# A change to a kernel

A Trainium2 kernel in raw Bass. Each change is traced through the code before it is run; then its result is given, and at the end why.

## The inputs

From the reference program:

~~~python
D_MODEL = 1024
BATCH = 1
SEQ = 512
DEPTH = 2
GRID_W = 64
CTX_LEN = 256
HEAD_DIM = 64
NA_HEADS = 8
NA_WIN_H = 8
NA_WIN_W = 16
GQA_Q_HEADS = 8
GQA_KV_HEADS = 2
GQA_REP = GQA_Q_HEADS // GQA_KV_HEADS
NA_WIDTH = NA_HEADS * HEAD_DIM
GQA_Q_WIDTH = GQA_Q_HEADS * HEAD_DIM
GQA_KV_WIDTH = GQA_KV_HEADS * HEAD_DIM
IN_SIZES = (NA_WIDTH, NA_WIDTH, NA_WIDTH, GQA_Q_WIDTH, GQA_KV_WIDTH, GQA_KV_WIDTH, D_MODEL, D_MODEL)
IN_COLS = sum(IN_SIZES)
IN_SPLITS = tuple(int(v) for v in np.cumsum(IN_SIZES)[:-1])
D_FF = -(-(8 * D_MODEL) // (3 * 256)) * 256
Q_BLOCK = 128
ROPE_THETA = 10000.0
EPS = 1e-6
SCALE = HEAD_DIM ** -0.5
DEPTH_2 = 1
CHUNK = 64
PLE_DIM = 256
D_MIX = D_MODEL
D_CONV = D_MIX // 2
D_LRU = D_MIX - D_CONV
CONV_HEADS = 8
LRU_HEADS = 8
LRU_HEAD_DIM = D_LRU // LRU_HEADS
CONV_WIDTH = 31
LRU_CONV_WIDTH = 4
LRU_C = 8.0
N_GROUPS = 4
EXPERTS_PER_GROUP = 8
N_EXPERTS = N_GROUPS * EXPERTS_PER_GROUP
TOP_K = 2
D_EXPERT = D_MODEL // 2
ROUTE_BLOCK = 128
def setup_inputs(seed=0):
    out = dict(first_inputs(seed))
    for name, value in second_inputs(seed + 1).items():
        if name != "x":
            out[name + "_2"] = value
    return out
def setup_inputs(seed=0):
    import zlib
    import numpy as np
    out = dict(_drawn_inputs(seed))
    spreads = {}
    factors = {'norm1': 4.526,
     'na_rpb': 4.149,
     'q_gain': 8.0,
     'k_gain': 8.0,
     'conv_dw_b_2': 2.967,
     'conv_ln_b_2': 3.854,
     'lru_b_r_2': 8.0,
     'lru_b_i_2': 13.361,
     'b_group_2': 4.986,
     'b_expert_2': 5.378,
     'g_ple_2': 7.754,
     'g_ple_proj_2': 2.884}
    for name, (base, spread) in spreads.items():
        noise = np.random.default_rng([zlib.crc32(name.encode()), seed]).standard_normal(out[name].shape)
        drawn = base * np.exp(spread * noise) if base else spread * noise
        out[name] = __import__('jax').numpy.asarray(drawn.astype(out[name].dtype))
    for name, factor in factors.items():
        out[name] = (out[name] * factor).astype(out[name].dtype)
    return out
~~~

## The kernel

This version passes the check below. Parts that the changes do not touch are left out, as marked.

~~~python
import concourse.bass as bass
from concourse import mybir
from contextlib import ExitStack
import numpy as np
P = 128
D = 1024
KD = D // P
NL, NC = 512, 256
T = NL + NC
LAYERS = 2
FF = 2816
KF = FF // P
# ... lines 13 to 53 left out
_v = 0
def _vec(name, n):
    global _v
    VEC[name] = _v
    _v += n
_vec("c2", 16)
for _l in range(LAYERS):
    for _name, _count in [("norm1", 8), ("norm2", 8), ("b_mod", 48), ("q_gain", 1), ("k_gain", 1)]:
        _vec(f"{_name}{_l}", _count)
_vec("final_norm", 8)
for _name, _count in [("g_mix", 8), ("conv_w", 124), ("conv_b", 4), ("ln_g", 4), ("ln_b", 4), ("lru_w", 16),
                      ("lru_b", 4), ("b_r", 4), ("b_i", 4), ("lam", 4), ("g_ffn", 8), ("g_ple", 8),
                      ("g_proj", 8), ("g_final", 8)]:
    _vec(_name, _count)
NV = _v
CST = {"ident": 0, "ones": 128, "blk": 256, "rot": 384, "cos": 512, "sin": 1024, "namask": 1536, "iota": 1600,
       "tri": 1664, "one": 1792, "eidx": 1920, "fold": 1956}
NCST = 1956 + 2
def attention_units(l):
    return [(na, t, qb, half) for na in (True, False) for t in range(4)
            for qb in range(6 if l == 0 else 4) for half in range(2)]
TAPS, LTAPS = 31, 4
SHORT_AT, RECURRENCE_AT = 12, 27
PE_CONV = (3,)
NG4, NE = 4, 32
CAP = 64
PAIRS = NE // 2
NR = NG4 + NE
def build(nc, stream, vecs, consts, xT, ctxT, rpb, experts, router, router_b, lru_w, w_ple, pT, w_gate, out):
    fp32 = mybir.dt.float32
    f32r = mybir.dt.float32r
    ALU = mybir.AluOpType
    ACT = mybir.ActivationFunctionType
    AX = mybir.AxisListType
    ds = bass.ds
    es = ExitStack()
    with es:
        def sb(name, shape):
            return es.enter_context(nc.sbuf_tensor(name, shape, fp32))
        def sem(name):
            return es.enter_context(nc.semaphore(name))
        rows = nc.dram_tensor("bias_rows", (LAYERS * 120, GRID, 128), fp32, kind="Internal").ap()
        rows_in = sem("bias_rows_copied")
        X = sb("X", [P, KD, T])
        def at(name, first, size, dtype=fp32):
            with ExitStack() as place:
                if first:
                    place.enter_context(nc.sbuf_tensor(f"below_{name}", [P, first], fp32))
                return place.enter_context(nc.sbuf_tensor(name, [P, size], dtype))
        B0 = 16384
        ring = at("ring", 0, RING * SLOT).rearrange("p (r n) -> p r n", n=SLOT)
        h_parts = at("h_parts", 4096, 2 * KD * T, f32r)
        B = at("first_block", B0, 26112)
        BR = at("half_slots", B0 + 22016, 4 * D, f32r)
        y_parts = at("y_parts", B0 + 9216, 2 * KD * T, f32r)
        kn_low, kg_low = at("na_k_lower", B0, 4 * T, f32r), at("gqa_k_lower", B0 + 9216, T, f32r)
        g_parts = at("hidden_parts", B0 + 4608, 2 * KH * T, f32r)
        scr = at("scratch", 0, 8192)
        h_plain = at("h_plain", 8192, KD * T)
        UW = at("second_block", 14336, 28160)
        half_slots2 = at("half_slots2", 4096, 4 * D, f32r)
        h2_parts = at("h2_parts", 14336 + 10384, 2 * KD * NL, f32r)
        mix_up, mix_low = at("mixed_upper", 14336, KD * NL, f32r), at("mixed_lower", 14336 + 8336, KD * NL, f32r)
        m_parts = at("expert_parts", 8192, KD * T, f32r)
# ... lines 118 to 124 stand in the diff
        cst = sb("cst", [P, NCST])
        sc2 = sb("sc2", [P, KD, 32])
        mrow = sb("mod_rows", [P, 256])
        mod = sb("mod", [P, LAYERS * 48, 2])
        amod = sb("amod", [P, LAYERS * 2, KD, 2])
        inv = sb("inverse_sums", [P, 2, P])
        small = sb("small", [P, 4, 8])
        qg8 = sb("qg8", [P, LAYERS])
        epsc = sb("epsc", [P, 1])
        q_parts = es.enter_context(nc.sbuf_tensor("q_parts", [P, 4, P], f32r))
        rms = sb("rms", [P, 6])
        def view(t, at, *shape):
            n = int(np.prod(shape))
            ap = t[:, at:at + n]
            return ap.rearrange("p (a b) -> p a b", b=shape[-1]) if len(shape) == 2 else ap
        HS = [view(h_parts, i * KD * T, KD, T) for i in range(2)]
        SR = [view(BR, i * 2 * D, 2, D) for i in range(2)]
        KU = view(BR, 0, 5, T)
        KL = [view(kn_low, 0, 4, T)[:, t, :] for t in range(4)] + [kg_low[:, :]]
        KNA, Y = view(B, 0, 4, T), view(B, 3072, 8, T)
        QNA, QG = view(B, 3072, 4, T), view(B, 6144, 4, T)
        KG = view(B, 9216, 1, T)
        V = view(B, 9984, 6, 640)
        RAWH, SQH, NGH, CGH = (view(B, 13824 + i * 1536, 2, T) for i in range(4))
        PB = view(B, 13824, 3, T)
        PT = view(B, 13824 + 3 * T, 3, T)
        BIAS = view(B, 13824 + 6 * T, 4, 14 * GRID)
        YS2 = [view(y_parts, i * KD * T, KD, T) for i in range(2)]
        M = Y
        MS2 = YS2
        RAW, SQ, CG = view(B, 0, 2, T), view(B, 1536, 2, T), view(B, 3072, 2, T)
        NG = SQ
        TM = view(B, 4608, 4, T)
        GS = [view(g_parts, i * KH * T, KH, T) for i in range(2)]
        RAW2, NG2, CG2 = view(UW, 19968, 2, T), view(UW, 24576, 2, T), view(UW, 26112, 2, T)
        H = view(h_plain, 0, KD, T)
        SR2 = [view(half_slots2, i * 2 * D, 2, D) for i in range(2)]
        H2 = [view(h2_parts, i * KD * NL, KD, NL) for i in range(2)]
        MIX = [view(mix_up, 0, KD, NL), view(mix_low, 0, KD, NL)]
        ps = [es.enter_context(nc.psum_tensor(f"ps{i}", [P, 1024], fp32)) for i in range(4)]
        ident = cst[:, 0:128]
        onesm = cst[:, CST["ones"]:CST["ones"] + P]
        ones1 = cst[:, CST["one"]:CST["one"] + P]
        tri = cst[:, CST["tri"]:CST["tri"] + P]
        blk = cst[:, CST["blk"]:CST["blk"] + P]
        rot = cst[:, CST["rot"]:CST["rot"] + P]
        cosT = cst[:, CST["cos"]:CST["cos"] + NL]
        sinT = cst[:, CST["sin"]:CST["sin"] + NL]
        fold = cst[:, CST["fold"]:CST["fold"] + 2]
        namask = cst[:, CST["namask"]:CST["namask"] + GRID]
        def vcol(name, i=0, n=1):
            return vec[:, VEC[name] + i:VEC[name] + i + n]
        loaded = [sem(f"slot{r}_loaded") for r in range(RING)]
        steps = sem("steps_done")
        evac = {"A": sem("scalar_evacuated"), "V": sem("vector_evacuated")}
        inputs = sem("inputs_loaded")
        x_loaded = sem("x_loaded")
        silu_done = sem("silu_done")
        mod_ready = sem("mod_ready")
        x_upd = sem("x_updated")
        squared = sem("squared")
        summed = sem("squares_summed")
        ms_ready = sem("mean_square_ready")
        spread = sem("rstd_spread")
# ... lines 189 to 235 left out
        XG = view(scr, 0, KD, 2 * CAP)
        SEL, SELG, SELT, GH = (scr[:, 1024 + 512 * i:1536 + 512 * i] for i in range(4))
        GT = view(scr, 3072, 4, 2 * CAP)
        mp = m_parts.rearrange("p (a b) -> p a b", b=T)
        PICK = mp[:, 0, 0:NL]
        YP = [mp[:, 2 + 2 * i:4 + 2 * i, 0:NL] for i in range(2)]
# ... lines 242 to 274 left out
        r_mask, r_pos, r_ok = sem("route_mask"), sem("route_positions"), sem("route_ready")
# ... lines 276 to 279 left out
        m_w, m_pick = sem("slot_weights_ready"), sem("picks_ready")
        m_xg, m_xga, m_xgv = sem("tokens_gathered"), sem("gathered_kept_a"), sem("gathered_kept_v")
        m_act, m_g, m_gt, m_gk = sem("expert_silu"), sem("expert_hidden"), sem("hidden_turned"), sem("hidden_kept")
        m_ysa, m_ysv = sem("expert_out_kept_a"), sem("expert_out_kept_v")
        m_sc, m_add = sem("scattered"), sem("added_to_x")
# ... lines 285 to 294 left out
        NGS = {n: NG if n < 5 else NG2 for n in range(9)}
        CGS = {n: CG if n < 5 else CG2 for n in range(9)}
# ... lines 297 to 313 left out
        def _(sp):
# ... lines 315 to 324 left out
            def load_phase(n0, count):
# ... lines 326 to 328 left out
                if rounds > 0:
                    with sp.Fori(1, 1 + rounds) as i:
# ... lines 331 to 354 left out
            sp.wait_ge(r_ok, 1)
            total = sp.value_load(total_i[0:1, 0:1], min_val=PAIRS, max_val=PAIRS * (NL // CAP))
            with sp.Fori(1, total) as i:
                j = i % PAIRS
# ... lines 359 to 361 left out
            sp.wait_ge(m_steps, 12 * total)
            for q in range(4):
                sp.dma_start(MR[:, q, :], w_gate[q]).then_inc(pg_in, 16)
            for k in range(KD):
                sp.wait_ge(x_upd, 17 + k)
                sp.dma_start(out[k * P:(k + 1) * P, :], X[:, k, 0:NL]).then_inc(xo, 16)
            sp.wait_ge(xo, 16 * KD)
        @block.tensor
        def _(pe):
# ... lines 371 to 432 left out
            for l in range(LAYERS):
# ... lines 434 to 558 left out
                with pe.Fori(1, 4) as i:
# ... lines 560 to 565 left out
                for hf in range(2):
# ... lines 567 to 572 left out
                    with pe.Fori(0, (KH - 3) // 2) as i:
# ... lines 574 to 584 left out
                    with pe.Fori(1, 4) as i:
# ... lines 586 to 593 left out
            def convolve(n):
                t = PE_CONV[n]
                pe.wait_ge(evac["V"], evacuated("V", s0 + 2 * t + 1))
                for d in range(TAPS):
                    c = n * TAPS + d
                    pe.wait_ge(diag, c + 1)
                    nc.tensor.matmul(ps[n][:, 0:NL], DG[:, c % NDG, :], UC[:, t, d:d + NL], start=d == 0,
                                     stop=d == TAPS - 1).then_inc(conv_p, 1)
            pe.wait_ge(evac["A"], evacuated("A", s0 + 15))
            pe.wait_ge(wb_in, 16 * 16)
            for j in range(8):
                t, g = j // 2, j % 2
                if g == 0:
                    pe.wait_ge(lconv, t + 1)
                if j >= 4:
                    pe.wait_ge(gact, j - 3)
                bank = ps[2 + (j % 4) // 2][:, 512 * (j % 2):512 * (j % 2) + 512]
                nc.tensor.matmul(bank, WB[:, g, t, :], XR[:, t, :], start=True, stop=True).then_inc(gpe, 1)
            for n in range(len(PE_CONV)):
                convolve(n)
            pe.wait_ge(gact, 8)
            pe.wait_ge(conv_k, 4)
            for t in range(4):
                last = nc.tensor.matmul(ps[2][:, 0:NL], onesm, CV[:, t, :], start=t == 0, stop=t == 3)
            last.then_inc(lnm, 1)
            for t in range(4):
                pe.wait_ge(lns, t + 1)
                last = nc.tensor.matmul(ps[3][:, 0:NL], onesm, TH[:, t, :], start=t == 0, stop=t == 3)
            last.then_inc(lnv, 1)
            s0 = 2 * SLOT0[2, "w_out2"]
            pe.wait_ge(ylru, 4)
            for j in range(8):
                s = s0 + j
                if j >= 2:
                    wait_half(s)
                product(s, MIX, NL, ready=(lambda k: pe.wait_ge(mix_lo, k + 1)) if j == 0 else None)
            spread_sum(6, NL)
            pe.wait_ge(r_in, 32)
            pe.wait_ge(lnr, 1)
            pe.wait_ge(h2, 16)
            for c in range(4):
                for k in range(KD):
                    last = nc.tensor.matmul(ps[3][:, c * 64:c * 64 + NR], H[:, k, c * P:(c + 1) * P], WR[:, k, :],
                                            start=k == 0, stop=k == KD - 1)
            last.then_inc(rl, 1)
            for c in range(3):
                if c < 2:
                    wait_half(2 * N_STREAM + c)
                for k in range(KD):
                    last = nc.tensor.transpose(ps[c][:, k * P:(k + 1) * P], H[:, k, c * P:(c + 1) * P], ident)
                last.then_inc(ht, 1)
            pe.wait_ge(htk_a, 1)
            pe.wait_ge(htk_v, 1)
            for k in range(KD):
                last = nc.tensor.transpose(ps[0][:, k * P:(k + 1) * P], H[:, k, 3 * P:4 * P], ident)
            last.then_inc(ht, 1)
            pe.wait_ge(r_mask, 1)
            for c in range(4):
                for b in range(c + 1):
                    nc.tensor.matmul(ps[3][:, c * 32:(c + 1) * 32], tri if b == c else ones1, SEL[:, b * 32:(b + 1) * 32],
                                     start=b == 0, stop=b == c)
            for b in range(4):
                last = nc.tensor.matmul(ps[3][:, 128:160], ones1, SEL[:, b * 32:(b + 1) * 32], start=b == 0, stop=b == 3)
            last.then_inc(r_pos, 1)
# ... lines 658 to 664 stand in the diff
                        last = nc.tensor.matmul(ps[0][:, k * P:(k + 1) * P], htok(c, k), SEL[:, c * P:(c + 1) * P],
                                                start=c == 0, stop=c == 3)
                last.then_inc(m_xg, 1)
            def turn_selection():
                for c in range(4):
                    last = nc.tensor.transpose(ps[3][:, c * P:(c + 1) * P], SELG[:, c * P:(c + 1) * P], ident)
                last.then_inc(m_selt, 1)
            pe.wait_ge(m_sel, 1)
# ... lines 673 to 679 stand in the diff
                    for kk in range(2):
                        q = 4 * w13 + 2 * kk
                        pe.wait_ge(m_load[q], 16 * i + 16)
                        pe.wait_ge(m_load[q + 1], 16 * i + 16)
                        for k in range(4):
                            for x in range(2):
                                w = MR[:, q + x, k * 512:(k + 1) * 512]
                                last = nc.tensor.matmul(ps[1][CAP * x:CAP * x + CAP, 512 * w13:512 * w13 + 512],
# ... lines 688 to 693 stand in the diff
                pe.wait_ge(m_g, i + 1)
                for k in range(4):
                    last = nc.tensor.transpose(ps[3][:, 512 + k * P:640 + k * P], GH[:, k * P:(k + 1) * P], ident)
                last.then_inc(m_gt, 1)
                pe.wait_ge(m_gk, i + 1)
                for kk in range(2):
                    q = 8 + 2 * kk
                    pe.wait_ge(m_load[q], 16 * i + 16)
                    pe.wait_ge(m_load[q + 1], 16 * i + 16)
                    for k in range(2):
                        for n in range(2):
                            for x in range(2):
                                w = MR[:, q + x, k * D + 512 * n:k * D + 512 * n + 512]
                                last = nc.tensor.matmul(ps[2][CAP * x:CAP * x + CAP, 512 * n:512 * n + 512],
                                                        GT[:, 2 * kk + k, x * CAP:(x + 1) * CAP], w,
                                                        start=kk == 0 and k == 0, stop=kk == 1 and k == 1)
# ... lines 710 to 727 stand in the diff
                if m >= 2:
                    pe.wait_ge(e_sq, m - 1)
                for k in range(2):
                    last = nc.tensor.matmul(ps[m % 2][:, 0:NL], WP[:, k, m * P:(m + 1) * P], PTT[:, k, :],
                                            start=k == 0, stop=k == 1)
                last.then_inc(e_pe, 1)
            spread_sum(7, NL)
            for m in range(KD):
                pe.wait_ge(e_sq, m + 1)
                last = nc.tensor.matmul(ps[3][:, 0:NL], onesm, EQ[:, m, :], start=m == 0, stop=m == KD - 1)
            last.then_inc(e_ms, 1)
            for m in range(KD):
                if m % 2 == 0:
                    pe.wait_ge(pg_in, 64)
                if m >= 2:
                    pe.wait_ge(pg_a, m - 1)
                w = MR[:, m // 2, :].rearrange("p (k n) -> p k n", n=256)
                for k in range(KD):
                    if m == 0:
                        pe.wait_ge(h2, 17 + k)
                    last = nc.tensor.matmul(ps[m % 2][:, 0:NL], w[:, k, (m % 2) * P:(m % 2 + 1) * P], H[:, k, 0:NL],
                                            start=k == 0, stop=k == KD - 1)
                last.then_inc(pg_pe, 1)
            spread_sum(8, NL)
        @block.scalar
        def _(act):
            act.dma_start(vec[:, :], vecs).then_inc(inputs, 16)
            act.dma_start(cst[:, :], consts).then_inc(inputs, 16)
            for k in range(KD):
                act.dma_start(X[:, k, 0:NL], xT[k * P:(k + 1) * P, :]).then_inc(x_loaded, 16)
                act.dma_start(X[:, k, NL:T], ctxT[k * P:(k + 1) * P, :]).then_inc(x_loaded, 16)
            act.wait_ge(inputs, 32)
            act.wait_ge(sc_zero, 1)
            act.activation(sc2[:, :, 0:2], vcol("c2", 0, 16).rearrange("p (k n) -> p k n", n=2), ACT.Silu)\
               .then_inc(silu_done, 1)
            def keep_mod(n):
                act.wait_ge(steps, 2 * n + 2)
                act.activation(mrow[:, :], ps[3][:, 512:768], ACT.Copy).then_inc(mod_kept, 1)
            def squares(n, nt, tiles=range(KD)):
                for m in tiles:
                    if n == 0:
                        act.wait_ge(x_loaded, 32 * (m + 1) if m == KD - 1 else 256)
                    elif n in (5, 8):
                        act.wait_ge(x_upd, (1 if n == 5 else 9) + m)
                    elif n == 6:
                        act.wait_ge(evac["V"], evacuated("V", 2 * SLOT0[2, "w_out2"] + m))
                    elif n != 7:
                        act.wait_ge(evac["V"], evacuated("V", updating_step(n, m)))
                    if m >= 2:
                        act.wait_ge(summed, 7 * n + m - 1)
                    act.activation(CGS[n][:, m % 2, 0:nt], X[:, m, 0:nt], ACT.Square).then_inc(squared, 1)
            def root(n, nt):
                act.wait_ge(ms_ready, n + 1)
                act.activation(rms[:, 0:nt // P], ps[2][:, 0:nt // P], ACT.Sqrt, bias=epsc[:, 0:1]).then_inc(rooted, 1)
            def upper_h(l, which, nt):
                n = 2 * l + which
                for k in range(KD):
                    act.wait_ge(normed, 8 * n + k + 1)
                    for kind, (a, b) in enumerate(((0, NL), (NL, nt))):
                        if a == b:
                            continue
                        dst = TM[:, k % 4, a:b] if k % 2 else HS[0][:, k, a:b]
                        last = act.activation(dst, TM[:, k % 4, a:b], ACT.Identity,
                                              bias=mod[:, 48 * l + 24 * which + k, kind:kind + 1])
# ... lines 792 to 804 left out
            for l in range(LAYERS):
# ... lines 806 to 933 left out
                with act.Fori(1, 4) as i:
# ... lines 935 to 944 left out
                for hf in range(2):
# ... lines 946 to 963 left out
                    with act.Fori(0, (KH - 3) // 2) as i:
# ... lines 965 to 1045 left out
            act.wait_ge(r_ok, 1)
            total = act.value_load(total_i[0:1, 0:1], min_val=PAIRS, max_val=PAIRS * (NL // CAP))
            def gathered(n):
                act.wait_ge(m_xg, 2 * n - 1)
                act.activation(scr[:, 0:512], ps[0][:, 0:512], ACT.Copy).then_inc(m_xga, 1)
# ... lines 1051 to 1053 left out
            gathered(1)
            slot_weights(1)
            with act.Fori(0, total) as i:
                act.wait_ge(m_steps, 12 * i + 4)
                act.activation(SGM, ps[1][:, 0:512], ACT.Silu).then_inc(m_act, 1)
                gathered(i + 2)
# ... lines 1060 to 1063 left out
                act.activation(YP[0], ps[2][:, :].rearrange("p (a b) -> p a b", a=2), ACT.Copy, scale=wslot[:, 0:1])\
                   .then_inc(m_ysa, 1)
                act.wait_ge(m_ysv, i + 1)
                slot_weights(i + 2)
            act.wait_ge(m_add, 8 * total + 1)
# ... lines 1069 to 1086 left out
        def _(pool):
            def sum_squares(n, nt, tiles=range(KD - 1)):
                total, sq = NGS[n], CGS[n]
                for m in tiles:
# ... lines 1091 to 1093 left out
                    if m == 0:
                        nc.gpsimd.tensor_copy(total[:, 0, 0:nt], sq[:, 0, 0:nt]).then_inc(summed, 1)
                    else:
                        pool.wait_ge(summed, 7 * n + m)
                        nc.gpsimd.tensor_tensor(total[:, 0, 0:nt], total[:, 0, 0:nt], sq[:, m % 2, 0:nt], ALU.add)\
# ... lines 1099 to 1129 left out
            def mask_bias(l, h):
# ... lines 1131 to 1133 left out
                nc.gpsimd.tensor_tensor(t3, t3, namask[:, None, :].to_broadcast([P, 14, GRID]), ALU.add).then_inc(bias_ok, 1)
            for l in range(LAYERS):
# ... lines 1136 to 1165 left out
                with pool.Fori(0, 4) as i:
# ... lines 1167 to 1172 left out
                for hf in range(2):
                    s0 = 2 * SLOT0[l, f"ffn_in{hf}"]
                    with pool.Fori(0, KH // 2) as i:
# ... lines 1176 to 1224 left out
        def _(dve):
# ... lines 1226 to 1234 left out
            def times_rstd(n, nt):
# ... lines 1236 to 1240 left out
                def lower_h(k):
                    dve.wait_ge(h_hi, 8 * n + k + 1)
                    for kind, a, b in kinds():
                        last = nc.vector.scalar_tensor_tensor(out=HS[1][:, k, a:b], in0=TM[:, k % 4, a:b],
                                                              scalar=mod[:, 48 * l + 24 * which + k, kind:kind + 1],
                                                              in1=HS[0][:, k, a:b].bitcast(fp32), op0=ALU.add,
                                                              op1=ALU.subtract)
                    last.then_inc(h_lov, 1)
                for k in range(KD):
                    if k >= 4:
                        dve.wait_ge((h_lov, h_lop)[k % 2], 4 * n + (k - 4) // 2 + 1)
                    for kind, a, b in kinds():
                        last = nc.vector.scalar_tensor_tensor(out=TM[:, k % 4, a:b], in0=X[:, k, a:b],
# ... lines 1254 to 1259 left out
            def mod_add(l, m0, m1, last=True):
                for kind in range(2):
                    nc.vector.tensor_tensor(mod[:, 48 * l + m0:48 * l + m1, kind],
                                            ps[3][:, 768 + 96 * l + 2 * m0 + kind:768 + 96 * l + 2 * m1:2],
                                            vcol(f"b_mod{l}", m0, m1 - m0), ALU.add).then_inc(mod_sum, 1)
                modc[0] += 2
                dve.wait_ge(mod_sum, modc[0])
            def mod_gain(l, which):
                for kind in range(2):
                    a = 48 * l + 24 * which + 8
                    ins = nc.vector.scalar_tensor_tensor(out=amod[:, 2 * l + which, :, kind], in0=mod[:, a:a + 8, kind],
                                                         scalar=1.0, in1=vcol(f"norm{which + 1}{l}", 0, 8),
                                                         op0=ALU.add, op1=ALU.mult)
# ... lines 1273 to 1282 left out
            for l in range(LAYERS):
# ... lines 1284 to 1298 left out
                def rope_head(t):
# ... lines 1300 to 1305 left out
                    nc.vector.tensor_tensor(dst, dst, CGH[:, t % 2, 0:NL], ALU.add).then_inc(g_q, 1)
# ... lines 1307 to 1327 left out
                for i in range(NU + 4):
                    if i < NU:
# ... lines 1330 to 1333 left out
                        if na and qb < 4:
# ... lines 1335 to 1337 left out
                            nc.vector.tensor_tensor(ps[i % 2][:, 0:512], ps[i % 2][:, 0:512],
                                                    BIAS[:, h % 4, at:at + 512], ALU.add).then_inc(s_m1, 1)
                            dve.wait_ge(s_m1, 32 * l + bias_units.index(i) + 1)
                        c0 = 0 if qb < 4 else 512
                        nc.vector.tensor_reduce(small[:, 0, c:c + 1], ps[i % 2][:, c0:T], AX.X, ALU.max, negate=True)\
# ... lines 1343 to 1375 left out
                def products(i):
                    for j in (1, 3):
                        for half in range(2):
# ... lines 1379 to 1388 left out
                            if j == 3:
                                dve.wait_ge(evac["V"], ev("V", s, 8, i))
                                nc.vector.tensor_tensor(tile, tile, mine, ALU.add).then_inc(merged, 1)
                products(0)
                with dve.Fori(1, 4) as i:
                    products(i)
                lower_y(MS2, M, 16 * l + 8)
                def update(s, g0, m):
                    dve.wait_ge(steps, s + 1)
                    for kind, (a, b) in enumerate(((0, NL), (NL, nt))):
# ... lines 1399 to 1401 left out
                        last = nc.vector.scalar_tensor_tensor(out=X[:, m, a:b], in0=ps[s % 2][:, a:b], scalar=gate,
                                                              in1=X[:, m, a:b], op0=ALU.mult, op1=ALU.add)
# ... lines 1404 to 1407 left out
                for hf in range(2):
# ... lines 1409 to 1425 left out
                    with dve.Fori(0, (KH - 3) // 2) as i:
# ... lines 1427 to 1432 left out
            for k in range(KD):
                nc.vector.scalar_tensor_tensor(out=X[:, k, 0:NL], in0=X[:, k, 0:NL], scalar=vcol("final_norm", k),
                                               in1=ps[2][:, 0:NL], op0=ALU.mult, op1=ALU.mult).then_inc(x_upd, 1)
            links = [0]
            def link(ins):
                links[0] += 1
                ins.then_inc(chain, 1)
                dve.wait_ge(chain, links[0])
            def plain_norm(n, name):
                rstd(n, NL)
                for k in range(KD):
                    nc.vector.scalar_tensor_tensor(out=H[:, k, 0:NL], in0=X[:, k, 0:NL], scalar=vcol(name, k),
# ... lines 1445 to 1455 left out
            link(nc.vector.tensor_scalar(L(2), L(1), 2.0, None, ALU.add))
# ... lines 1457 to 1460 left out
            for odd in range(15, 1, -2):
                link(nc.vector.scalar_tensor_tensor(out=L(4), in0=L(4), scalar=1.0 / odd, in1=L(3), op0=ALU.add, op1=ALU.mult))
            link(nc.vector.scalar_tensor_tensor(out=L(4), in0=L(4), scalar=1.0, in1=L(2), op0=ALU.add, op1=ALU.mult))
            link(nc.vector.tensor_scalar(L(5), lam, -1.0, 0.0, ALU.mult, ALU.max))
            link(nc.vector.scalar_tensor_tensor(out=L(5), in0=L(4), scalar=2.0, in1=L(5), op0=ALU.mult, op1=ALU.add))
# ... lines 1466 to 1477 left out
            def recurrence_inputs():
                dve.wait_ge(lconv, 4)
                dve.wait_ge(gact, 8)
                for t in range(4):
                    dve.wait_ge(lexp, t + 1)
                    link(nc.vector.tensor_tensor(LH[:, t, :], LA[:, t, :], LA[:, t, :], ALU.mult))
                    nc.vector.scalar_tensor_tensor(out=TH[:, t, :], in0=LH[:, t, :], scalar=1.0, in1=TH[:, t, :],
                                                   op0=ALU.add, op1=ALU.mult).then_inc(lm2, 1)
                    link(nc.vector.tensor_tensor(LU[:, t, :], LU[:, t, :], XR[:, t, :], ALU.mult))
            for d in range(TAPS):
                if d == RECURRENCE_AT:
                    recurrence_inputs()
                for n, t in enumerate(mine):
                    src, w = UC[:, t, d:d + NL], vcol("conv_w", 4 * d + t)
                    if d == 0:
                        ins = nc.vector.tensor_scalar(CV[:, t, :], src, w, vcol("conv_b", t), ALU.mult, ALU.add)
                    else:
                        dve.wait_ge(conv_t, len(mine) * (d - 1) + n + 1)
                        ins = nc.vector.scalar_tensor_tensor(out=CV[:, t, :], in0=src, scalar=w, in1=CV[:, t, :],
                                                             op0=ALU.mult, op1=ALU.add)
                    ins.then_inc(conv_t, 1) if d < TAPS - 1 else ins.then_inc(conv_k, 1)
                if d == SHORT_AT:
                    dve.wait_ge(evac["A"], evacuated("A", s0 + 11))
                    for t in range(4):
                        link(nc.vector.tensor_scalar(XR[:, t, :], XL[:, t, 0:NL], vcol("lru_w", t), vcol("lru_b", t),
                                                     ALU.mult, ALU.add))
                        for e in range(1, LTAPS):
                            ins = nc.vector.scalar_tensor_tensor(out=XR[:, t, :], in0=XL[:, t, e:e + NL],
                                                                 scalar=vcol("lru_w", 4 * e + t), in1=XR[:, t, :],
                                                                 op0=ALU.mult, op1=ALU.add)
                            link(ins) if e < LTAPS - 1 else ins.then_inc(lconv, 1)
            for t in range(4):
                dve.wait_ge(lsq, t + 1)
                link(nc.vector.tensor_tensor(LU[:, t, :], LU[:, t, :], TH[:, t, :], ALU.mult))
                link(nc.vector.tensor_tensor_scan(LH[:, t, :], LA[:, t, :], LU[:, t, :], 0.0, ALU.mult, ALU.add))
                nc.vector.tensor_tensor(LH[:, t, :], LH[:, t, :], GL[:, t, :], ALU.mult).then_inc(ylru, 1)
            dve.wait_ge(lnm, 1)
            for t in range(4):
                nc.vector.scalar_tensor_tensor(out=CV[:, t, :], in0=ps[2][:, 0:NL], scalar=-2.0, in1=CV[:, t, :],
                                               op0=ALU.mult, op1=ALU.add).then_inc(lnc, 1)
# ... lines 1518 to 1528 left out
            for t in range(4):
                lower_mix(4 + t, CV[:, t, :])
            for m in range(KD):
                s = 2 * SLOT0[2, "w_out2"] + m
                dve.wait_ge(steps, s + 1)
                nc.vector.tensor_tensor(X[:, m, 0:NL], ps[s % 2][:, 0:NL], X[:, m, 0:NL], ALU.add).then_inc(evac["V"], 1)
            plain_norm(6, "g_ffn")
            def r3(ap, n):
                return ap.rearrange("p (c n) -> p c n", n=n)
            def over(ap, n):
                return ap[:, :, None].to_broadcast([P, ap.shape[1], n])
            eidx = cst[:, CST["eidx"]:CST["eidx"] + NE]
            LG, EM, EQU = rtile(0, 4, NR), rtile(144, 4, NE), rtile(272, 4, NE)
            CAND, OH1, OH2 = rtile(400, 4, NE), rtile(528, 4, NE), rtile(656, 4, NE)
            g4 = rtile(784, 4, NG4)
            GEQ, GCAND, GHOT, GSH = (rtile(800 + 16 * i, 4, NG4) for i in range(4))
            col4 = [scr[:, 880 + 4 * i:884 + 4 * i] for i in range(8)]
            gmax, gbest, gsum, m1, b1, m2, dif, den = col4
            def hottest(hot, vals, eq, cand, top, best, n):
                link(nc.vector.tensor_reduce(top, vals, AX.X, ALU.max))
                link(nc.vector.tensor_tensor(eq, vals, over(top, n), ALU.is_equal))
                idx = eidx[:, 0:n][:, None, :].to_broadcast([P, 4, n])
                link(nc.vector.scalar_tensor_tensor(out=cand, in0=eq, scalar=100.0, in1=idx, op0=ALU.mult,
                                                    op1=ALU.subtract))
                link(nc.vector.tensor_reduce(best, cand, AX.X, ALU.max))
                link(nc.vector.tensor_tensor(hot, cand, over(best, n), ALU.is_equal))
            dve.wait_ge(rl, 1)
            dve.wait_ge(r_in, 32)
            link(nc.vector.tensor_tensor(LG, r3(ps[3][:, 0:256], 64)[:, :, 0:NR],
                                         rb[:, None, :].to_broadcast([P, 4, NR]), ALU.add))
            link(nc.vector.tensor_copy(g4, LG[:, :, 0:NG4]))
            hottest(GHOT, g4, GEQ, GCAND, gmax, gbest, NG4)
            nc.vector.tensor_tensor(GSH, g4, over(gmax, NG4), ALU.subtract).then_inc(re1, 1)
            link(nc.vector.tensor_scalar(GEQ, GHOT, 1e30, -1e30, ALU.mult, ALU.add))
            for g in range(NG4):
                link(nc.vector.tensor_tensor(EM[:, :, 8 * g:8 * g + 8], LG[:, :, NG4 + 8 * g:NG4 + 8 * g + 8],
                                             GEQ[:, :, g:g + 1].to_broadcast([P, 4, 8]), ALU.add))
            hottest(OH1, EM, EQU, CAND, m1, b1, NE)
            link(nc.vector.scalar_tensor_tensor(out=EM, in0=OH1, scalar=-3e30, in1=EM, op0=ALU.mult, op1=ALU.add))
            hottest(OH2, EM, EQU, CAND, m2, b1, NE)
            mask = r3(SEL[:, 0:128], NE)
            nc.vector.tensor_tensor(mask, OH1, OH2, ALU.add).then_inc(r_mask, 1)
            nc.vector.tensor_tensor(dif, m2, m1, ALU.subtract).then_inc(re1, 1)
            for c in range(4):
                dve.wait_ge(ht, c + 1)
                nc.vector.tensor_copy(htok_half(c, 1), ps[c % 3][:, 512:1024].rearrange("p (a b) -> p a b", a=2))\
                    .then_inc(htk_v, 1)
            dve.wait_ge(re2, 2)
            link(nc.vector.tensor_reduce(gsum, GSH, AX.X, ALU.add))
            link(nc.vector.tensor_scalar(den, dif, 1.0, None, ALU.add))
            link(nc.vector.tensor_tensor(gsum, gsum, den, ALU.mult))
            link(nc.vector.reciprocal(m1, gsum))
            link(nc.vector.tensor_tensor(m2, m1, dif, ALU.mult))
            link(nc.vector.tensor_tensor(OH1, OH1, over(m1, NE), ALU.mult))
            link(nc.vector.tensor_tensor(OH2, OH2, over(m2, NE), ALU.mult))
            link(nc.vector.tensor_tensor(gate[:, :, :], OH1, OH2, ALU.add))
            dve.wait_ge(r_pos, 1)
            link(nc.vector.scalar_tensor_tensor(out=pos[:, :, :], in0=r3(ps[3][:, 0:128], NE), scalar=1.0, in1=mask,
                                                op0=ALU.add, op1=ALU.mult))
            link(nc.vector.tensor_scalar(pos[:, :, :], pos[:, :, :], -1.0, None, ALU.add))
            cnt = scr[:, 912:944]
            link(nc.vector.tensor_copy(cnt, ps[3][:, 128:160]))
            link(nc.vector.tensor_reduce(gmax[:, 0:1], cnt, AX.X, ALU.max))
            passes = scr[:, 944:952]
            link(nc.vector.tensor_scalar(passes, cst[:, CST["iota"]:CST["iota"] + 8], float(CAP), None, ALU.mult))
# ... lines 1594 to 1602 stand in the diff
            shape4 = [P, 4, 2, CAP]
            def select(j, first=False):
                two = pos[:, :, ds(2 * j, 2)] if not first else pos[:, :, 0:2]
                wts = gate[:, :, ds(2 * j, 2)] if not first else gate[:, :, 0:2]
                nc.vector.tensor_tensor(sel4, iota[:, None, None, :].to_broadcast(shape4),
                                        two[:, :, :, None].to_broadcast(shape4), ALU.is_equal).then_inc(m_eq, 1)
                return two, wts
            def picks(n):
                dve.wait_ge(m_w, n)
                nc.vector.tensor_scalar(PICK, SELT, 0.0, None, ALU.is_gt).then_inc(m_pick, 1)
            def gathered(n):
                dve.wait_ge(m_xg, 2 * n)
                nc.vector.tensor_copy(scr[:, 512:1024], ps[0][:, 512:1024]).then_inc(m_xgv, 1)
            two, wts = select(0, True)
            dve.wait_ge(m_eq, 1)
            nc.vector.tensor_tensor(selg4, sel4, wts[:, :, :, None].to_broadcast(shape4), ALU.mult).then_inc(m_sel, 1)
            nc.vector.tensor_scalar(two, two, -float(CAP), None, ALU.add).then_inc(m_add, 1)
            def select_next(n):
                dve.wait_ge(m_selt, n)
                two, wts = select(n % PAIRS)
# ... lines 1623 to 1632 stand in the diff
                dve.wait_ge(m_ysa, i + 1)
                nc.vector.scalar_tensor_tensor(out=YP[1], in0=ps[2][:, :].rearrange("p (a b) -> p a b", a=2),
# ... lines 1635 to 1646 stand in the diff
            link(nc.vector.reciprocal(RE, RE))
            dve.wait_ge(e_k, 8)
            for m in range(KD):
                nc.vector.scalar_tensor_tensor(out=EB[:, m, :], in0=EB[:, m, :], scalar=vcol("g_proj", m), in1=RE,
                                               op0=ALU.mult, op1=ALU.mult).then_inc(e_ok, 1)
            for m in range(KD):
                dve.wait_ge(pg_a, m + 1)
                dve.wait_ge(e_ok, m + 1)
                link(nc.vector.tensor_tensor(PG[:, m % 2, :], PG[:, m % 2, :], EB[:, m, :], ALU.mult))
                nc.vector.tensor_tensor(X[:, m, 0:NL], X[:, m, 0:NL], PG[:, m % 2, :], ALU.add).then_inc(x_upd, 1)
            rstd(8, NL)
            for k in range(KD):
                nc.vector.scalar_tensor_tensor(out=X[:, k, 0:NL], in0=X[:, k, 0:NL], scalar=vcol("g_final", k),
                                               in1=ps[2][:, 0:NL], op0=ALU.mult, op1=ALU.mult).then_inc(x_upd, 1)
def slots(w):
    k, n = w.shape
    return w.reshape(k // P, P, n // 256, 256).transpose(2, 1, 0, 3).reshape(n // 256, P, -1)
def lay_out(x):
    f = np.float32
    z = np.zeros((N_STREAM, P, SLOT), f)
    def put(l, name, blocks):
        n = SLOT0[l, name]
        for b in blocks:
            z[n:n + b.shape[0], :, :b.shape[2]] = b
            n += b.shape[0]
    for l in range(LAYERS):
        wm, w = x["w_mod"][l], x["w_in"][l]
        if l == 0:
            put(0, "mod_head", [slots(wm[:, :2048])])
            put(0, "mod_rest", [slots(wm[:, 2048:]), slots(x["w_mod"][1][:, :2048])])
        else:
            put(1, "mod_rest", [slots(wm[:, 2048:])])
        naq, nak, nav, gq, gk, gv, ga, gb = np.split(w, np.cumsum([512, 512, 512, 512, 128, 128, 1024]), axis=1)
        order = [h for t in range(4) for h in (t, t + 4)]
        gq = gq.reshape(D, 8, HD)[:, order].reshape(D, 512)
        put(l, "gq", [slots(gq)])
        put(l, "gkv", [slots(np.concatenate([gk, gv], axis=1))])
        put(l, "nak", [slots(nak)])
        put(l, "naq", [slots(naq)])
        put(l, "nav", [slots(nav)])
        ga, gb, pa = slots(ga), slots(gb), slots(x["w_pa"][l])
        pb = slots(x["w_pb"][l].reshape(8, HD, D)[order].reshape(512, D))
        put(l, "merge", [b[j:j + 1] for j in range(4) for b in (ga, pa, gb, pb)])
        put(l, "w_o", [slots(x["w_o"][l])])
        wf = x["w_ffn_in"][l].reshape(D, 2, KF, P).transpose(0, 2, 1, 3).reshape(D, KF * 256)
        wo = x["w_ffn_out"][l].reshape(2, KH * P, D)
        for hf in range(2):
            put(l, f"ffn_in{hf}", [slots(wf)[hf * KH:(hf + 1) * KH]])
            put(l, f"ffn_out{hf}", [slots(rows[:, 256 * j:256 * j + 256]) for j in range(4)
                                    for rows in np.split(wo[hf], [FFQ[0] * P])])
    v = np.zeros((P, NV), f)
    def col(name, a):
        a = np.asarray(a).reshape(-1, P).T
        v[:, VEC[name]:VEC[name] + a.shape[1]] = a
    v[:, VEC["c2"]:VEC["c2"] + 16:2] = x["c"].reshape(KD, P).T
    v[:, VEC["c2"] + 1:VEC["c2"] + 16:2] = x["c_ctx"].reshape(KD, P).T
    for l in range(LAYERS):
        for name in ("norm1", "norm2", "b_mod"):
            col(f"{name}{l}", x[name][l])
        for name in ("q_gain", "k_gain"):
            col(f"{name}{l}", np.tile(x[name][l], 2))
    col("final_norm", x["final_norm"])
    for name, src in (("g_mix", "g_mix"), ("conv_b", "conv_dw_b"), ("ln_g", "conv_ln_g"), ("ln_b", "conv_ln_b"),
                      ("conv_w", "conv_dw_w"), ("lru_w", "lru_conv_w"), ("lru_b", "lru_conv_b"), ("b_r", "lru_b_r"),
                      ("b_i", "lru_b_i"), ("lam", "lru_lambda"), ("g_ffn", "g_ffn"), ("g_ple", "g_ple"),
# ... lines 1712 to 1717 left out
    def chunks(w, rows, per):
        w = w.reshape(PAIRS, 2, rows // P // per, per, P, -1).transpose(0, 2, 1, 4, 3, 5)
        return w.reshape(PAIRS, -1, P, SLOT)
# ... lines 1721 to 1771 left out
~~~

## The check

Each version is built for the chip and then run in the instruction-level simulator with its race detector on. The run must end, and the outputs must be finite and agree with the reference within bounds. A version can fail by a data race, a semaphore race, a deadlock, NaN or inf, wrong values, a read of memory that it has not written, or a refusal by the build. The simulator fills memory that was never written with NaN and refuses most reads of bytes that still belong to an earlier tile. The race detector takes semaphore waits and drains, with what follows from them, as order. Queue order serves between TensorE's matmuls and transposes, except in the row-tile case below; on another engine it does not order a compute instruction's write after an earlier compute instruction's read, whatever the distance. It also counts as data races, when nothing orders them, two engines on one PSUM bank and 32-partition quadrant, reads included; two matmuls from different row tiles of one tiling mode into one bank and quadrant; and two Pool instructions in which different Q7 cores both read or both write the same 16 partitions, the cores being counted from each operand's start partition. A wait on an engine's compute instruction covers its earlier compute instructions. Most reads of SBUF or PSUM bytes last written under another tensor's name are refused, padding included.

## Change 1, to the kernel above

~~~diff
--- before.py
+++ after.py
@@ -118,7 +118,7 @@
         es.enter_context(nc.sbuf_tensor("common_memory", [P, 42496], fp32))
         gate = sb("gate", [P, 4, NE])
         pos = sb("pos", [P, 4, NE])
-        total_i = nc.sbuf_tensor("total_i", [P, 1], mybir.dt.int32)
+        total_i = nc.sbuf_tensor("total_i", [P, 2], mybir.dt.int32)
         total_i = es.enter_context(total_i)
         lam8 = sb("lam8", [P, 8, 4])
         vec = sb("vec", [P, NV])
@@ -658,7 +658,8 @@
             pe.wait_ge(htk_a, 4)
             pe.wait_ge(htk_v, 4)
             pe.wait_ge(r_ok, 1)
-            total = pe.value_load(total_i[0:1, 0:1], min_val=PAIRS, max_val=PAIRS * (NL // CAP))
+            rest = pe.value_load(total_i[0:1, 1:2], min_val=PAIRS - 1, max_val=PAIRS * (NL // CAP) - 1)
+            total = rest + 1
             def gather(half):
                 for k in range(4 * half, 4 * half + 4):
                     for c in range(4):
@@ -673,7 +674,18 @@
             gather(0)
             gather(1)
             turn_selection()
-            with pe.Fori(0, total) as i:
+            def scatter(p, tiles):
+                for m in tiles:
+                    if m == 0:
+                        pe.wait_ge(m_pick, p + 1)
+                        pe.wait_ge(m_ysv, p + 1)
+                    if m >= 2:
+                        pe.wait_ge(m_add, 8 * p + m)
+                    for x in range(2):
+                        last = nc.tensor.matmul(ps[0][:, 512 * (m % 2):512 * (m % 2) + 512],
+                                                YP[x][:, m // 4, (m % 4) * P:(m % 4 + 1) * P], PICK, start=x == 0, stop=x == 1)
+                    last.then_inc(m_sc, 1)
+            def expert_pair(i, before=None):
                 pe.wait_ge(m_xga, i + 1)
                 pe.wait_ge(m_xgv, i + 1)
                 for w13 in range(2):
@@ -688,6 +700,8 @@
                                                         XG[:, 4 * kk + k, x * CAP:(x + 1) * CAP], w,
                                                         start=kk == 0 and k == 0, stop=kk == 1 and k == 3)
                         last.then_inc(m_steps, 2)
+                        if before is not None:
+                            scatter(before, (2 * (2 * w13 + kk), 2 * (2 * w13 + kk) + 1))
                 pe.wait_ge(m_sel, i + 2)
                 pe.wait_ge(m_add, 8 * i + 1)
                 gather(0)
@@ -710,18 +724,13 @@
                     last.then_inc(m_steps, 2)
                 gather(1)
                 pe.wait_ge(m_w, i + 1)
-                pe.wait_ge(m_pick, i + 1)
                 turn_selection()
-                pe.wait_ge(m_ysv, i + 1)
-                for m in range(KD):
-                    if m < 2:
-                        pe.wait_ge((m_xga, m_xgv)[m], i + 2)
-                    if m >= 2:
-                        pe.wait_ge(m_add, 8 * i + m)
-                    for x in range(2):
-                        last = nc.tensor.matmul(ps[0][:, 512 * (m % 2):512 * (m % 2) + 512],
-                                                YP[x][:, m // 4, (m % 4) * P:(m % 4 + 1) * P], PICK, start=x == 0, stop=x == 1)
-                    last.then_inc(m_sc, 1)
+            expert_pair(0)
+            with pe.Fori(0, rest) as i:
+                expert_pair(i + 1, i)
+            pe.wait_ge(m_xga, rest + 2)
+            pe.wait_ge(m_xgv, rest + 2)
+            scatter(rest, range(KD))
             pe.wait_ge(p_in, 32)
             pe.wait_ge(m_add, 8 * total + 1)
             for m in range(KD):
@@ -1594,9 +1603,11 @@
             link(nc.vector.tensor_tensor(passes, passes, gmax[:, 0:1].to_broadcast([P, 8]), ALU.is_lt))
             link(nc.vector.tensor_reduce(gmax[:, 1:2], passes, AX.X, ALU.add))
             link(nc.vector.tensor_scalar(gmax[:, 2:3], gmax[:, 1:2], float(PAIRS), None, ALU.mult))
-            nc.vector.tensor_copy(total_i[:, :], gmax[:, 2:3]).then_inc(r_ok, 1)
+            link(nc.vector.tensor_scalar(gmax[:, 3:4], gmax[:, 2:3], -1.0, None, ALU.add))
+            nc.vector.tensor_copy(total_i[:, :], gmax[:, 2:4]).then_inc(r_ok, 1)
             dve.wait_ge(r_ok, 1)
-            total = dve.value_load(total_i[0:1, 0:1], min_val=PAIRS, max_val=PAIRS * (NL // CAP))
+            rest = dve.value_load(total_i[0:1, 1:2], min_val=PAIRS - 1, max_val=PAIRS * (NL // CAP) - 1)
+            total = rest + 1
             iota = cst[:, CST["iota"]:CST["iota"] + CAP]
             sel4 = SEL.rearrange("p (c x n) -> p c x n", c=4, x=2)
             selg4 = SELG.rearrange("p (c x n) -> p c x n", c=4, x=2)
@@ -1623,10 +1634,15 @@
                 dve.wait_ge(m_eq, n + 1)
                 nc.vector.tensor_tensor(selg4, sel4, wts[:, :, :, None].to_broadcast(shape4), ALU.mult).then_inc(m_sel, 1)
                 nc.vector.tensor_scalar(two, two, -float(CAP), None, ALU.add).then_inc(m_dec, 1)
-            gathered(1)
-            picks(1)
-            select_next(1)
-            with dve.Fori(0, total) as i:
+            def add_to_x(p):
+                for m in range(KD):
+                    dve.wait_ge(m_sc, 8 * p + (m + 1))
+                    nc.vector.tensor_tensor(X[:, m, 0:NL], ps[0][:, 512 * (m % 2):512 * (m % 2) + 512], X[:, m, 0:NL],
+                                            ALU.add).then_inc(m_add, 1)
+            def expert_pair(i, before=None):
+                if before is not None:
+                    add_to_x(before)
+                picks(i + 1)
                 dve.wait_ge(m_act, i + 1)
                 dve.wait_ge(m_steps, 12 * i + 8)
                 nc.vector.tensor_tensor(GH, ps[1][:, 512:1024], SGM, ALU.mult).then_inc(m_g, 1)
@@ -1635,12 +1651,13 @@
                                                scalar=wslot[:, 0:1], in1=YP[0].bitcast(fp32), op0=ALU.mult,
                                                op1=ALU.subtract).then_inc(m_ysv, 1)
                 gathered(i + 2)
-                for m in range(KD):
-                    dve.wait_ge(m_sc, 8 * i + (m + 1))
-                    nc.vector.tensor_tensor(X[:, m, 0:NL], ps[0][:, 512 * (m % 2):512 * (m % 2) + 512], X[:, m, 0:NL],
-                                            ALU.add).then_inc(m_add, 1)
-                picks(i + 2)
                 select_next(i + 2)
+            gathered(1)
+            select_next(1)
+            expert_pair(0)
+            with dve.Fori(0, rest) as i:
+                expert_pair(i + 1, i)
+            add_to_x(rest)
             dve.wait_ge(m_add, 8 * total + 1)
             plain_norm(7, "g_ple")
             dve.wait_ge(e_rt, 1)
~~~

### Trace

1. Hunks in order.
   - `total_i` grows from [P,1] to [P,2] int32.
   - PE loads `rest` from column 1 and forms `total = rest + 1`.
   - PE gains `scatter(p, tiles)` (ps[0], YP, PICK, `m_pick`, `m_ysv`, `m_add`, `m_sc`) and `expert_pair(i, before)`. Two scatter tiles follow each `(w13, kk)` step.
   - PE's end-of-trip scatter goes, with its `m_pick`, `m_ysv`, `m_xga` and `m_xgv` waits. Pair 0 is peeled, the loop runs `rest` trips, and a final scatter follows two waits.
   - DVE writes `gmax[:, 3:4]`, copies two columns to `total_i` and loads `rest`.
   - DVE gains `add_to_x` and `expert_pair`. Picks move from the end of the previous trip to after the previous pair's adds, and a final `add_to_x(rest)` follows.

2. Are the new operands legal and written before they are read? `gmax` is `scr[:, 880:884]`, four columns, so `gmax[:, 3:4]` exists. `link(...)` waits on its write before `tensor_copy(total_i[:, :], gmax[:, 2:4])`, shape [P,2] on both sides. With `passes` sum s, column 0 holds 16s and column 1 holds 16s-1, exact in fp32; the stated bounds are 15 and 127. PE waits `r_ok` 1 before its load, and DVE, SP and ACT do likewise. Growth is 4 bytes per partition. `rest + 1`, `8 * total + 1` and `(i + 3) % PAIRS` are the same kind of expression as `12 * total` and `i % PAIRS`.

3. PE, pair 0. It waits `m_xga` 1 and `m_xgv` 1, then runs w13 into ps[1], `m_steps` reaching 2, 4, 6, 8, with no scatter. `m_sel` 2 comes from DVE's `select_next(1)`, which needs `m_selt` 1, already issued by the prologue's `turn_selection()`. `m_add` 1 comes from the first `two` decrement. `gather(0)` raises `m_xg` to 3. DVE in the meantime does `gathered(1)`, `select_next(1)` and `picks(1)`. The last needs `m_w` 1 from ACT's `slot_weights(1)`, called before ACT's loop. No cycle appears in the printed lines.

4. PE, pair 1 (`before=0`). Does the first scatter overwrite gathered tokens not yet copied? Pair 1 begins with `m_xga` 2 and `m_xgv` 2, the copies of the tokens gathered into both ps[0] banks during pair 0. So tiles 0 and 1 (banks 0 and 1) find them free. Tile 2 waits `m_add` 8·0+2 = 2, which is the initial one plus add 0: the read of bank 0 is over. Tile 7 waits 7, meaning add 5 is done, the last reader of bank 1. DVE's add m waits `m_sc` m+1, so PE and DVE never share a bank at once. Then `m_add` 8·1+1 = 9 holds `gather(0)` until all eight adds are done; this also covers `gather(1)` on bank 1.

5. Middle trip, pair 7 with before 6. Scatter needs `m_pick` 7 and `m_ysv` 7; DVE's pair 6 ran `picks(7)` and the YP[1] instruction that gives `m_ysv` 7. Tile 2 waits 50 = 1+48+1. The gather waits 57 = 1+56. The counts continue correctly.

6. Last trip. With total 16, `rest` is 15; the loop's last call is pair 15, before 14. Afterwards PE waits `m_xga` 17 and `m_xgv` 17: ACT's trip 15 runs `gathered(17)` and DVE's pair 15 runs `gathered(17)`. `scatter(15)` needs `m_pick` 16 and `m_ysv` 16, both given in DVE's pair 15. `add_to_x(15)` takes `m_sc` 121 to 128 and brings `m_add` to 129 = 8·16+1, the value PE, ACT and DVE wait for.

7. PICK now lives across a pair boundary. Could DVE rewrite it while PE still reads it? `picks(i + 1)` follows `add_to_x(i - 1)`, whose last wait is `m_sc` 8i, the last matmul reading the old PICK. The following scatter waits `m_pick`. Closed in both directions.

8. SELT: is ACT able to overwrite it before the later `picks(i+1)` has read it? ACT's printed line `act.wait_ge(m_ysv, i + 1)` stands before `slot_weights(i + 2)`. On DVE, `m_ysv` i+1 is raised after `picks(i+1)`, and a wait on a compute instruction covers the engine's earlier compute instructions. The body of `slot_weights` is left out, but the call follows the wait. The same wait protects `wslot` against DVE's scalar read.

9. PE dropped the `m_pick` wait before `turn_selection()`. That transpose writes only ps[3] columns 0 to 511; `picks` reads SELT in SBUF, not ps[3]. `m_w` i+1 remains. It formerly guarded the same bank against the ACT side, whose exact lines are left out. No DVE instruction in the printed loop reads ps[3].

10. YP now has to survive until the next pair's w13 phase. DVE's next YP[1] write waits `m_ysa` i+1. ACT's next YP[0] write reads ps[2], the output of that pair's w2 matmuls, which PE issues after all eight scatter tiles. The wait giving ACT that order is in lines 1060 to 1063, left out; the copy cannot read ps[2] correctly without w2's completion, and the Trainium skill's TensorE page states that MATMULs start and complete in program order. So that completion implies scatter is done.

11. ps[2] reuse: the old wait on `m_ysv` at the end of a trip is gone. For pair i≥1 the scatter's `m_ysv` i wait comes before w2 of pair i, and DVE gave it after waiting `m_ysa` i, so both readers are finished. ps[1] reuse stays behind `m_g` i+1.

12. Does the interleaving spoil an open accumulation? The w13 group in ps[1] is open between kk 0 and kk 1 while scatter starts groups in ps[0]. The skill's PSUM page says a `first_mm` clears only the bank holding its output, so ps[1]'s bits stay. Scatter writes 128 partitions at K=128, w13 writes column halves at K=128; no differing row tiles meet in one bank.

13. Deadlock over the moved DVE order: DVE pair i needs, in order, `m_sc` 8i (PE w13 of pair i), `m_w` i+1 (ACT's end of trip i-1, after `m_selt` i+1 of PE's trip i-1), `m_act`, `m_steps` 12i+8, `m_ysa`, `m_xg` 2i+4, `m_selt` i+2. PE in pair i needs from DVE only `m_pick` i, `m_ysv` i and the adds during w13, then `m_g` i+1. ACT's `gathered(i+2)` needs `m_xg` 2i+3, which PE raises before its `m_g` wait. Every edge points backward.

14. SP's weight reloads count `m_steps`, still 12 per pair and still on the last matmul of each weight group. X's adds of successive pairs are ordered through PE's `m_add` 8i+1 and DVE's next `m_sc` wait. SEL and SELG are rewritten only after `m_selt`, which follows both gathers.

15. Weighing: no count or lifetime fails in the printed lines. The riskiest new access is the carried read of YP and PICK by `scatter(before)`, closed for PICK by `dve.wait_ge(m_sc, 8 * p + (m + 1))` preceding `picks(i + 1)`, and for YP by program order before w2. The remaining doubt sits in the unseen ACT lines and the loads behind `p_in`. The forecast is a pass.

Verdict before the run: it passes the check (chance of passing: 88 in 100).

### Result

The version passed the check. It also gave the right result on a Trainium2 chip.

## Why change 1 passed

A near version failed with a data race:

~~~text
PsumBankConflict: PSUM bank conflict (core 0): DVE READ(ps0) and the earlier PE WRITE(ps0) both use PSUM bank 1, partitions 0-31, and nothing orders them: the earlier instruction is PE instruction #14153 and engine DVE is only synchronized with PE instructions through #14145.
Prior Instruction I-12331 :  PE Matmult out=[dt.float32@ps0_set+512:[[1024, 128], [1, 512]]] in=[dt.float32r@expert_parts_set:[[6144, 128], [1, 512]], dt.float32r@expert_parts_set+3200:[[6144, 128], [1, 128]]] start_tensor_calc=False stop_tensor_calc=True tile_size=(128, 128) tile_position=(0, 0)  update:S[scattered]++1
[cut]
~~~

From that version to this one:

~~~diff
--- before.py
+++ after.py
@@ -729,4 +729,6 @@
             with pe.Fori(0, rest) as i:
                 expert_pair(i + 1, i)
+            pe.wait_ge(m_xga, rest + 2)
+            pe.wait_ge(m_xgv, rest + 2)
             scatter(rest, range(KD))
             pe.wait_ge(p_in, 32)
~~~

The weakest place is the last `scatter(rest, range(KD))`, after the loop. Its first two tiles write both banks of `ps[0]`. These banks hold the tokens last gathered, which ACT copies from `ps[0][:, 0:512]` and DVE from `ps[0][:, 512:1024]`. Inside `scatter`, tiles 0 and 1 wait only for `m_pick` and `m_ysv`, and DVE raises `m_ysv` before it calls `gathered(i + 2)`, so neither wait covers that copy.

In the loop, the wait on `m_xgv` at the head of `expert_pair` covers it. After the loop only `pe.wait_ge(m_xgv, rest + 2)` does. ACT's copy is ordered even without `pe.wait_ge(m_xga, rest + 2)`: ACT issues it before the `YP[0]` instruction that raises `m_ysa`, and DVE waits for `m_ysa` before it raises `m_ysv`.

The near version lacks exactly these two. Its message names a PE write to `ps0_set+512`, with `expert_parts_set+3200` as an operand: 4·768+128, so `YP[1]`, tile 1. The message does not print the DVE read, but in the printed loop DVE reads bank 1 of `ps[0]` only in `gathered` and in the adds, and each add waits on `m_sc` for its own tile, so the read is the copy in `gathered`. The numbers fit: DVE was synchronized through #14145 and #14153 is eight later, as are four transposes and four scatter matmuls after the last gather matmul.

The kernel before the change held tiles 0 and 1 with `pe.wait_ge((m_xga, m_xgv)[m], i + 2)`. The check's rule decides: two engines on one PSUM bank and quadrant need an order. The skill's PSUM page says such a collision is also a hardware error.

The trace in hindsight. The forecast was right. Steps 4 and 6 decided it: step 4 says why tiles 0 and 1 need the copies done, and step 6 matches 17 with `gathered(17)` on both engines. Step 13 is false where it says "needs from DVE only `m_pick` i, `m_ysv` i and the adds during w13, then `m_g` i+1": PE also waits for `m_xgv` i+1 and `m_sel` i+2, both given in DVE's pair i-1, so no cycle follows. Step 15 ranks YP and PICK first, while the near version broke at the final scatter. Steps 8 and 10 lean on left-out ACT lines; the result shows that those and the `p_in` loads gave no failure in this run.

To carry over. When a consumer is carried into the next loop trip, its final call after the loop lacks the waits at the head of a trip; check that each bank it overwrites is ordered there, by a wait of its own or through another, after that bank's last reader.
